# A change to a kernel

A Trainium2 kernel in Tile. Each change is traced through the code before it is run; then its result is given, and at the end why.

## The inputs

From the reference program:

~~~python
D_MODEL = 1024
BATCH = 1
SEQ = 512
DEPTH = 1
D_MIX = D_MODEL
GLA_HEADS = 4
GLA_DV = D_MIX // 2 // GLA_HEADS
GLA_DK = GLA_DV // 2
GLA_LOWRANK = 16
GLA_TAU = 16.0
GLA_CHUNK = 64
SWA_HEADS = 8
SWA_KV_HEADS = 2
SWA_HD = (D_MIX - GLA_HEADS * GLA_DV) // SWA_HEADS
SWA_WINDOW = 128
D_FF = 2816
CONV_K = 3
EPS = 1e-6
GLA_Q = GLA_HEADS * GLA_DK
GLA_K = GLA_HEADS * GLA_DK
GLA_V = GLA_HEADS * GLA_DV
GLA_R = GLA_HEADS * GLA_DV
SWA_Q = SWA_HEADS * SWA_HD
SWA_K = SWA_KV_HEADS * SWA_HD
SWA_V = SWA_KV_HEADS * SWA_HD
SPLITS = (GLA_Q, GLA_K, GLA_V, GLA_R, GLA_LOWRANK, SWA_Q, SWA_K, SWA_V)
P_IN = sum(SPLITS)
DEPTH_2 = 2
CHUNK = 64
Q_BLOCK = 128
N_A_LAYERS = DEPTH_2 // 2
N_B_LAYERS = DEPTH_2 - N_A_LAYERS
CONV_WIDTH = 31
D_FF_2 = 4 * D_MODEL
N_HEADS = 8
QK_NOPE_DIM = 128
QK_ROPE_DIM = 64
QK_HEAD_DIM = QK_NOPE_DIM + QK_ROPE_DIM
V_HEAD_DIM = 128
Q_LORA_RANK = 384
KV_LORA_RANK = 256
ROPE_BASE = 10000.0
RMS_EPS = 1e-6
LN_EPS = 1e-5
def setup_inputs(seed=0):
    out = dict(first_inputs(seed))
    for name, value in second_inputs(seed + 1).items():
        if name != "x":
            out[name + "_2"] = value
    return out
def setup_inputs(seed=0):
    import zlib
    import numpy as np
    out = dict(_drawn_inputs(seed))
    spreads = {}
    factors = {'mix_norm': 3.714,
     'b_alpha': 4.248,
     'gla_norm': 7.533,
     'q_norm': 8.0,
     'k_norm': 8.0,
     'sinks': 46.592,
     'ffn_norm': 5.154,
     'conv_b': 4.861,
     'conv_b_pw1_2': 22.92,
     'mla_q_norm_g_2': 14.218,
     'mix_pre_g_2': 4.415,
     'mix_post_g_2': 6.663,
     'ffn_pre_g_2': 5.66,
     'ffn_post_g_2': 6.447,
     'conv_b_dw_2': 8.0,
     'conv_ln_g_2': 7.412,
     'conv_ln_b_2': 8.0,
     'conv_b_pw2_2': 8.0,
     'kv_in_g_2': 4.255,
     'kv_norm_g_2': 5.19}
    for name, (base, spread) in spreads.items():
        noise = np.random.default_rng([zlib.crc32(name.encode()), seed]).standard_normal(out[name].shape)
        drawn = base * np.exp(spread * noise) if base else spread * noise
        out[name] = __import__('jax').numpy.asarray(drawn.astype(out[name].dtype))
    for name, factor in factors.items():
        out[name] = (out[name] * factor).astype(out[name].dtype)
    return out
~~~

## The kernel

This version passes the check below. Parts that the changes do not touch are left out, as marked.

~~~python
from contextlib import ExitStack
from types import SimpleNamespace
import numpy as np
import concourse.bass as bass
import concourse.tile as tile
from concourse import mybir
F32 = mybir.dt.float32
F32R = mybir.dt.float32r
I32 = mybir.dt.int32
BF16 = mybir.dt.bfloat16
AF = mybir.ActivationFunctionType
ALU = mybir.AluOpType
AX = mybir.AxisListType
P = 128
L = 512
D = 1024
NB = 4
KT = 8
EPS = 1e-6
LN_EPS = 1e-5
CW = 31
MSCALE = 192.0 ** -0.5
NEG = -1e30
CONV_PE = [1, 3, 5, 6, 7]
CONV_DVE = [0, 2, 4]
PV = {}
# ... lines 27 to 33 left out
PV_W = _n
RV = {n: i for i, n in enumerate((
# ... lines 36 to 38 left out
CN = {}
# ... lines 40 to 45 left out
CN_W = _n
class First:
    def __init__(self, b, src, e):
        self.b, self.src, self.e = b, src, e
    def early(self):
        self.w1 = self.b.weights(self.src[:, 2:4], spare=True)
    def before(self):
        self.w0 = self.b.weights(self.src[:, 0:2])
    def tasks(self, xs, rs):
        return []
    def units(self, xs):
        b, e, ws = self.b, self.e, [self.w0, self.w1]
        ps = [b.pa(), b.pa(), b.pst(), b.pb()]
        for i, ns in enumerate((slice(0, 256), slice(256, 512))):
            yield 0, [f"{e}xs{2 * i}", f"{e}xs{2 * i + 1}"]
            if i == 1:
                b.ready = [b.weights(self.src[:, a:a + 2], pin=True) for a in (4, 6)]
            for j in range(4):
                b.mm_a(ps[j], ws[j // 2], j % 2, xs, ns)
                yield 2.6, []
        b.first = (ps[:2], ps[2:])
class End:
    def before(self):
        pass
    def units(self, xs):
        yield 0, []
class Builder:
    def __init__(self, ctx, tc, t, out, dbg=None, upto=99):
# ... lines 74 to 78 left out
        pool = lambda name, bufs, **k: ctx.enter_context(tc.tile_pool(name=name, bufs=bufs, **k))
        self.pc = pool("pc", 1)
        self.pw = pool("pw", 3)
        self.px = pool("px", 10)
        self.pk = pool("pk", 8)
        self.pg = pool("pg", 2)
        self.ps = pool("ps", 24)
        psum = bass.MemoryType.PSUM
        self.qa = pool("qa", 2, space=psum)
        self.qb = pool("qb", 2, space=psum)
        self.qt = pool("qt", 3, space=psum)
        self.qs = pool("qs", 1, space=psum)
    def name(self, s="t"):
        self.cnt += 1
        return f"{s}{self.cnt}"
    def x8(self, shape=(P, 4, L), dt=F32R):
        return self.px.tile(list(shape), dt, tag="x8", name=self.name("x"))
    def k4(self, shape=(P, D), dt=F32):
        return self.pk.tile(list(shape), dt, tag="k4", name=self.name("q"), bufs=3)
    def k2(self, shape=(P, L), dt=F32):
        return self.pk.tile(list(shape), dt, tag="k2", name=self.name("k"))
    def sl(self, shape, dt=F32):
        return self.ps.tile(list(shape), dt, tag="w", name=self.name("s"), bufs=2)
    def sm(self, n):
        tag, bufs = ("s", 24) if n <= 12 else ("sl", 4)
        return self.ps.tile([P, n], F32, tag=tag, name=self.name("s"), bufs=bufs)
    def pa(self, shape=(P, L)):
        return self.qa.tile(list(shape), F32, tag="a", name=self.name("pa"))
    def pb(self, shape=(P, L)):
        return self.qb.tile(list(shape), F32, tag="b", name=self.name("pb"))
    def pt(self, shape=(P, L)):
        return self.qt.tile(list(shape), F32, tag="t", name=self.name("pt"))
    def pst(self, shape=(P, L)):
        return self.qs.tile(list(shape), F32, tag="st", name=self.name("pst"))
    def load(self, src):
        raw = self.pw.tile(list(src.shape), F32, tag="raw", name=self.name("wr"), bufs=2)
        self.nc.sync.dma_start(out=raw, in_=src)
        return raw
    def weights(self, src, spare=False, pin=False):
        nc = self.nc
        raw = self.load(src)
        shape = list(src.shape)
        if spare:
            hi, lo = self.x8(shape), self.x8(shape)
        else:
            hi = self.pw.tile(shape, F32R, tag="hi", name=self.name("wh"))
            lo = self.pw.tile(shape, F32R, tag="lo", name=self.name("wl"))
        a = nc.scalar.activation(out=hi, in_=raw, func=AF.Copy)
        b = nc.vector.tensor_tensor(out=lo, in0=raw, in1=hi.bitcast(F32), op=ALU.subtract)
        if pin:
            self.tc.keep_in_program_order(a)
            self.tc.keep_in_program_order(b)
        return hi, lo
    def weights_by(self, src):
        nc = self.nc
        raw = self.pw.tile(list(src.shape), F32, tag="raw", name=self.name("wr"), bufs=2)
        hi = self.pw.tile(list(src.shape), F32R, tag="hi", name=self.name("wh"))
        lo = self.pw.tile(list(src.shape), F32R, tag="lo", name=self.name("wl"))
        for k in range(src.shape[1]):
            nc.sync.dma_start(out=raw[:, k], in_=src[:, k])
            self.split(raw[:, k], hi[:, k], lo[:, k])
        return hi, lo
    def next_weights(self, src):
        return self.ready.pop(0) if self.ready else self.weights(src)
    def split(self, src, hi, lo):
        self.nc.scalar.activation(out=hi, in_=src, func=AF.Copy)
        self.nc.vector.tensor_tensor(out=lo, in0=src, in1=hi.bitcast(F32), op=ALU.subtract)
    def mm3(self, out, lh, ll, rh, rl, first, last):
        mm = self.nc.tensor.matmul
        mm(out=out, lhsT=lh, rhs=rh, start=first, stop=False)
        mm(out=out, lhsT=lh, rhs=rl, start=False, stop=False)
        mm(out=out, lhsT=ll, rhs=rh, start=False, stop=last)
    def new_xs(self, n=2):
        return [(self.x8(), self.x8()) for _ in range(n)]
    def mm_a(self, ps, w, j, x, ns=slice(0, L), nk=KT):
        for kt in range(nk):
            xh, xl = x[kt // 4]
            self.mm3(ps[:, ns], w[0][:, j, kt, :], w[1][:, j, kt, :], xh[:, kt % 4, ns], xl[:, kt % 4, ns], kt == 0, kt == nk - 1)
    def mm_a2(self, w, x):
        ps = [self.pa(), self.pa()]
        for j in range(2):
            self.mm_a(ps[j], w, j, x)
        return ps
    def first_a(self, src, e=""):
        return First(self, src, e)
    def chains(self, name, ssq, xs, rs, post=None, e=""):
        nc = self.nc
        G = []
        def chain(blk):
            yield 0, [f"{e}A{blk}"]
            if not G:
                G.append(self.row(name))
            ss = ssq[blk]
            if post is not None:
                ss = self.post_block(blk, post(blk), ss)
            r = self.rstd2(ss)
            rs.append(r)
            hn = [self.k2(), self.k2()]
            for hf in range(2):
                nc.vector.scalar_tensor_tensor(out=hn[hf], in0=self.hs(blk, hf), scalar=r, in1=G[0][:, hf * L:(hf + 1) * L],
                                               op0=ALU.mult, op1=ALU.mult)
            self.sig(f"{e}T{blk}", 7.0 if post else 3.0)
            yield 0, [f"{e}T{blk}"]
            if not xs:
                xs.extend(self.new_xs())
            for hf in range(2):
                self.to_xs(hn[hf], xs[hf:hf + 1], blk)
            self.sig(f"{e}xs{blk}", 1.8)
            yield 0.9, []
        return [chain(blk) for blk in range(NB)]
    def last_units(self, units, nxt, xs, e=""):
        for i, (blk, hf) in enumerate(units):
            if hf == 1:
                self.sig(f"{e}A{blk}", 1.4)
            if i == 0:
                nxt.before()
            yield 2.6, []
        yield from nxt.units(xs)
    def mm_b(self, xg, src, evac, blk_outer=False, after=None):
        for _ in self.mm_b_units(xg, src, evac, blk_outer, after):
            pass
    def weights_b(self, src, hf):
        n = src.shape[1] // D
        return self.weights(src[:, hf * n * L:(hf + 1) * n * L].rearrange("p (k c) -> p k c", c=L))
    def mm_b_units(self, xg, src, evac, blk_outer=False, after=None, w=None):
        n = src.shape[1] // D
        w = w or [self.weights_b(src, hf) for hf in range(2)]
        if blk_outer:
            order = [(blk, hf) for blk in range(NB) for hf in range(2)]
        else:
            order = [(blk, hf) for hf in range(2) for blk in range(NB)]
        for blk, hf in order:
            ts = slice(blk * P, (blk + 1) * P)
            ps = self.pb()
            for k in range(n):
                self.mm3(ps, xg[0][:, k, ts], xg[1][:, k, ts], w[hf][0][:, k, :], w[hf][1][:, k, :], k == 0, k == n - 1)
            evac(blk, hf, ps)
            if after is not None and hf == 1:
                after(blk)
            yield blk, hf
    def newton(self, c, v, scale, bias):
        nc = self.nc
        r, a = self.sm(1), self.sm(1)
        nc.scalar.activation(out=r, in_=v, func=AF.Ln, scale=scale, bias=bias)
        nc.scalar.activation(out=r, in_=r, func=AF.Exp, scale=-0.5)
        nc.vector.tensor_scalar(out=a, in0=r, scalar1=c, scalar2=r, op0=ALU.mult, op1=ALU.mult)
        nc.vector.scalar_tensor_tensor(out=r, in0=a, scalar=1.5, in1=r, op0=ALU.add, op1=ALU.mult)
        return r
    def rstd(self, ss, d, eps):
        c = self.sm(1)
        self.nc.vector.tensor_scalar(out=c, in0=ss, scalar1=-0.5 / d, scalar2=-0.5 * eps, op0=ALU.mult, op1=ALU.add)
        return self.newton(c, ss, 1.0 / d, self.eps[eps])
    def rstd2(self, ss, d=D):
        nc = self.nc
        v, c, c2 = self.sm(1), self.sm(1), self.sm(1)
        nc.vector.tensor_scalar(out=v, in0=ss[0], scalar1=1.0 / d, scalar2=EPS, op0=ALU.mult, op1=ALU.add)
        nc.vector.tensor_scalar(out=c, in0=ss[0], scalar1=-0.5 / d, scalar2=-0.5 * EPS, op0=ALU.mult, op1=ALU.add)
        nc.vector.scalar_tensor_tensor(out=c2, in0=ss[1], scalar=-0.5 / d, in1=c, op0=ALU.mult, op1=ALU.add)
        return self.newton(c2, ss[1], 1.0 / d, v)
    def table(self):
        self.tc.keep_in_program_order(self.nc.scalar.preload_act_table_set("natural_log_exp_and_others"))
# ... lines 240 to 242 left out
        r, c, hi, ps = r[:n], c[:n], hi[:n], ps[:n]
# ... lines 244 to 252 left out
    def spread(self, r, i):
        ps = self.pt()
        rows = slice(32 * i, 32 * i + 32)
        for k, part in enumerate(r):
            self.nc.tensor.matmul(out=ps, lhsT=self.sel[rows], rhs=part[rows], start=k == 0, stop=k == 1)
        return ps
    def rsqrt(self, v, n):
        nc = self.nc
        y, c, a = self.sm(n), self.sm(n), self.sm(n)
        nc.vector.tensor_scalar(out=y.bitcast(I32), in0=v.bitcast(I32), scalar1=1, scalar2=None, op0=ALU.logical_shift_right)
        nc.vector.tensor_scalar(out=y.bitcast(I32), in0=y.bitcast(I32), scalar1=-1.0, scalar2=float(0x5F3759DF),
                                op0=ALU.mult, op1=ALU.add)
        nc.vector.tensor_scalar(out=c, in0=v, scalar1=-0.5, scalar2=None, op0=ALU.mult)
        for _ in range(3):
            nc.vector.tensor_tensor(out=a, in0=y, in1=y, op=ALU.mult)
            nc.vector.tensor_tensor(out=a, in0=a, in1=c, op=ALU.mult)
            nc.vector.scalar_tensor_tensor(out=y, in0=a, scalar=1.5, in1=y, op0=ALU.add, op1=ALU.mult)
        return y
    def row(self, name, n=D):
        g = self.pg.tile([P, n], F32, tag="g", name=self.name("g"))
        i = RV[name]
        self.nc.sync.dma_start(out=g, in_=self.t["rvec"][i:i + 1, 0:n].to_broadcast([P, n]))
        return g
    def sumsq(self, src, n=D):
        ss = self.sm(1)
        j = self.k2((P, n), BF16)
        self.nc.scalar.activation(out=j, in_=src, func=AF.Square, accum_out=ss)
        return ss
    def to_xs(self, hn, dst, blk):
        nc = self.nc
        i = 0
        for hi, lo in dst:
            m = hi.shape[1]
            pt = self.pt((P, m, P))
            for k in range(m):
                nc.tensor.transpose(pt[:, k, :], hn[:, i * P:(i + 1) * P], self.ident)
                i += 1
            ts = slice(blk * P, (blk + 1) * P)
            self.split(pt, hi[:, :, ts], lo[:, :, ts])
    def hs(self, blk, hf):
        return self.h[:, blk, hf * L:(hf + 1) * L]
    def norm_block(self, blk, g):
        r = self.rstd2([self.sumsq(self.hs(blk, hf), L) for hf in range(2)])
        hn = [self.k2(), self.k2()]
        for hf in range(2):
            self.nc.vector.scalar_tensor_tensor(out=hn[hf], in0=self.hs(blk, hf), scalar=r, in1=g[:, hf * L:(hf + 1) * L],
                                                op0=ALU.mult, op1=ALU.mult)
        return hn
    def post_block(self, blk, mg, ss):
        r = self.rstd2(ss)
        out = []
        for hf in range(2):
            self.nc.vector.scalar_tensor_tensor(out=self.hs(blk, hf), in0=mg[hf], scalar=r, in1=self.hs(blk, hf),
                                                op0=ALU.mult, op1=ALU.add)
            out.append(self.sumsq(self.hs(blk, hf), L))
        return out
# ... lines 309 to 327 left out
    def sig(self, name, lat=0.0):
        self.sigs.append((name, lat))
    def acc_tiles(self):
        a = [self.x8((P, 2, D), F32) for _ in range(2)]
        return [a[blk // 2][:, blk % 2, :] for blk in range(NB)]
    def add_to(self, dst, ps):
        self.nc.vector.tensor_tensor(out=dst, in0=dst, in1=ps, op=ALU.add)
    def h_add(self, blk, hf, ps):
        self.add_to(self.hs(blk, hf), ps)
    def h_add_ss(self, ssq):
        def f(blk, hf, ps):
            self.add_to(self.hs(blk, hf), ps)
            ssq.setdefault(blk, []).append(self.sumsq(self.hs(blk, hf), L))
        return f
    def dump(self, key, ap):
        if key in self.dbg:
            self.nc.sync.dma_start(out=self.dbg[key], in_=ap)
    def setup(self):
        nc, t = self.nc, self.t
        self.h = self.pc.tile([P, NB, D], F32, name="h")
        for hf in range(2):
            nc.sync.dma_start(out=self.hs(0, hf), in_=t["x"][0:P, hf * L:(hf + 1) * L])
        self.cst = self.pc.tile([P, CN_W], F32, name="cst")
# ... lines 351 to 353 left out
        self.sel = self.pc.tile([P, P], F32R, name="sel")
        e = self.pc.tile([P, 2], F32, name="eps")
# ... lines 356 to 358 left out
        self.ones = self.pc.tile([P, 64], F32, name="ones")
        nc.vector.memset(self.ones, 1.0)
        self.table()
    def setup_late(self):
        nc, t = self.nc, self.t
        nc.sync.dma_start(out=self.cst[:, P:], in_=t["cst"][:, P:])
        self.causal = self.pc.tile([P, P], I32, name="causal")
        nc.sync.dma_start(out=self.causal, in_=t["causal"])
        pv = self.pc.tile([P, PV_W], F32, name="pv")
        nc.sync.dma_start(out=pv, in_=t["pvec"])
        self.v = {n: pv[:, a:a + w] for n, (a, w) in PV.items()}
        nc.scalar.activation(out=self.sel, in_=self.c["sel"], func=AF.Copy)
    def load_x(self, blk):
        self.nc.sync.dma_start(out=self.h[:, blk, :], in_=self.t["x"][blk * P:(blk + 1) * P, :])
    def wide(self, name):
        k = self.k2()
        self.nc.sync.dma_start(out=k, in_=self.t[name])
        return k
    def block1_mix(self, first):
# ... lines 378 to 381 left out
        swab = self.k4((P, 8, 256), BF16)
        gv = self.x8((P, NB, L), F32)
        sv = self.k2((P, NB, P))
        glr = self.sl((P, NB, 16))
        wa2 = self.sl((16, 256))
        sinks, qkn = self.sm(8), self.sm(1)
        rmask = self.k2()
        def late():
            self.setup_late()
            nc.sync.dma_start(out=wa2, in_=t["w_alpha2"])
            nc.sync.dma_start(out=rmask, in_=t["rmask"])
            i = RV["sinks"]
            nc.sync.dma_start(out=sinks, in_=t["rvec"][i:i + 1, 0:8].to_broadcast([P, 8]))
            stage = self.x8((P, 8, 256), F32)
            nc.sync.dma_start(out=stage, in_=t["swab"])
            nc.scalar.activation(out=swab, in_=stage, func=AF.Copy)
            nc.vector.scalar_tensor_tensor(out=qkn, in0=self.v["q_norm"], scalar=0.125, in1=self.v["k_norm"], op0=ALU.mult, op1=ALU.mult)
        X = {"xs": []}
        ssq = {}
        def dense():
            hn = [self.norm_block(0, gm)]
            for blk in range(NB):
                for hf in range(2):
                    self.to_xs(hn[blk][hf], xs[hf:hf + 1], blk)
# ... lines 406 to 409 left out
                if blk < 3:
                    hn.append(self.norm_block(blk + 1, gm))
                ts = slice(blk * P, (blk + 1) * P)
                for half in range(2):
                    ps = self.pb()
                    cs = slice(half * 328, half * 328 + 328)
                    for kt in range(KT):
                        wh, wl = wv[kt // 3]
                        xh, xl = xs[kt // 4]
                        self.mm3(ps[:, :328], xh[:, kt % 4, ts], xl[:, kt % 4, ts], wh[:, kt % 3, cs], wl[:, kt % 3, cs],
                                 kt == 0, kt == KT - 1)
                    if half == 0:
                        nc.scalar.activation(out=gv[:, blk, 0:328], in_=ps[:, :328], func=AF.Copy)
                    else:
                        nc.scalar.activation(out=gv[:, blk, 328:512], in_=ps[:, :184], func=AF.Copy)
                        nc.vector.tensor_copy(sv[:, blk, :], ps[:, 184:312])
                        nc.vector.tensor_copy(glr[:, blk, :], ps[:, 312:328])
# ... lines 427 to 429 left out
            self.sig("v", 0.8)
            gkq = X["gkq"] = self.x8((P, 4, L), F32)
            sk = X["sk"] = self.k2()
            sq = X["sq"] = self.x8((P, 4, L), F32)
            heads = [sk] + [sq[:, i, :] for i in range(4)]
            w = None
            for i in range(13):
                if i % 2 == 0:
                    w = self.weights(t["w1a"][:, i:min(i + 2, 13)], spare=i == 0)
                ps = self.pa()
                self.mm_a(ps, w, i % 2, xs)
                if i < 4:
                    nc.scalar.activation(out=gkq[:, i, :], in_=ps, func=AF.Copy)
                    self.sig(f"gkq{i}", 0.8)
                elif i < 9:
                    nc.scalar.activation(out=heads[i - 4], in_=ps, func=AF.Copy)
                    q = X[f"sqr{i - 4}"] = self.k2()
                    nc.scalar.activation(out=q, in_=ps, func=AF.Square)
                    self.sig(f"sqr{i - 4}", 1.4)
                else:
                    if i == 9:
                        X["gr"] = self.x8((P, 4, L), F32)
                    nc.scalar.activation(out=X["gr"][:, i - 9, :], in_=ps, func=AF.Copy)
                    if i == 12:
                        self.sig("gr", 0.8)
# ... lines 455 to 457 left out
            for _ in self.mm_b_units(X["og"], t["w_out"][:, 0:4 * D], self.h_add):
                yield 2.6, []
            yield 0, [f"ow{n}" for n in range(NB)]
            yield from self.last_units(self.mm_b_units(X["ow"], t["w_out"][:, 4 * D:8 * D], self.h_add_ss(ssq), True), first, X["xs"])
        def gates():
# ... lines 463 to 476 left out
        def glr_t():
            yield 0, ["v"]
            ps = self.pt((16, L))
            for blk in range(NB):
                nc.tensor.transpose(ps[:, blk * P:(blk + 1) * P], glr[:, blk, :], self.ident)
            X["glrT"] = self.k2((16, L))
            nc.vector.tensor_copy(X["glrT"], ps)
            X["S"] = self.x8((P, 2, 8, P), F32)
            self.sig("glrT", 0.8)
            yield 0.4, []
        def gla_pair(p):
# ... lines 488 to 512 left out
            yield 0.9, [f"kd{p}"]
            ptk = self.pt((P, NB, P))
            for blk in range(NB):
                nc.tensor.transpose(ptk[:, blk, :], e[:, blk * P:(blk + 1) * P], self.ident)
            kT = self.k2((P, NB, P))
            nc.scalar.activation(out=kT, in_=ptk, func=AF.Copy)
            self.sig(f"kT{p}", 0.8)
            yield 0.45, [f"kT{p}"]
            S = Sall[:, p]
            cs = [self.pt((P, 4, P)), self.pt((P, 4, P))]
            for par in range(2):
                rows = slice(64 * par, 64 * par + 64)
                for n in range(par, 7, 2):
                    for hh in range(2):
# ... lines 527 to 529 left out
            for n in range(7):
                c_ = cs[n % 2][:, n // 2, :]
                if n == 0:
                    nc.vector.tensor_copy(S[:, 1, :], c_)
                else:
                    nc.vector.scalar_tensor_tensor(out=S[:, n + 1, :], in0=S[:, n, :], scalar=dc[:, n:n + 1], in1=c_,
                                                   op0=ALU.mult, op1=ALU.add)
            self.sig(f"S{p}", 2.8)
            yield 1.6, []
        def gla_head(hd):
            p, hh = hd // 2, hd % 2
            rows = slice(64 * hh, 64 * hh + 64)
            yield 0, [f"qe{p}"]
            gkq = X["gkq"]
            ke, qe = gkq[rows, p, :], gkq[rows, 2 + p, :]
            pA = self.pt((P, NB, P))
            for blk in range(NB):
                ts = slice(blk * P, (blk + 1) * P)
                nc.tensor.matmul(out=pA[:, blk, :], lhsT=ke[:, ts], rhs=qe[:, ts], start=True, stop=True)
            A = self.k2((P, NB, P))
            nc.vector.tensor_tensor(out=A.bitcast(I32), in0=pA.bitcast(I32),
                                    in1=self.causal.unsqueeze(1).to_broadcast([P, NB, P]), op=ALU.bitwise_and)
            self.sig(f"GA{hd}", 1.0)
            yield 0.9, [f"GA{hd}", f"S{p}"]
            po = self.pt((P, L))
            for blk in range(NB):
                nc.tensor.matmul(out=po[:, blk * P:(blk + 1) * P], lhsT=gv[:, blk, hd * P:(hd + 1) * P], rhs=A[:, blk, :],
                                 start=blk == 0, stop=False, skip_group_check=True)
            for n in range(1, 8):
                cs_ = slice(n * 64, (n + 1) * 64)
                nc.tensor.matmul(out=po[:, cs_], lhsT=X["S"][rows, p, n, :], rhs=qe[:, cs_], start=False, stop=n == 7,
                                 skip_group_check=True)
            if "ogl" not in X:
                X["ogl"] = self.x8((P, 4, L), F32)
            nc.scalar.activation(out=X["ogl"][:, hd, :], in_=po, func=AF.Copy)
            X["nh"] = X.get("nh", 0) + 1
            if X["nh"] == 4:
# ... lines 567 to 571 left out
        def gla_norm():
            yield 0, ["q"]
            ps = self.pst()
            for i in range(4):
                nc.tensor.matmul(out=ps[32 * i:32 * i + 32, :], lhsT=self.ones[:, 0:32], rhs=X["q"][i], start=True, stop=True)
            X["r1"] = self.rstd_wide(ps, P, P, EPS)
            self.sig("r1", 5.0)
            yield 0.9, []
# ... lines 580 to 601 left out
        def swa_block(n, wait):
            yield 0, [f"sn{i}" for i in range(4)] + wait
            sk, sq = X["sk"], X["sq"]
            k0 = 0 if n == 0 else 1
            w = 128 + 128 * k0
            qs = slice(n * P, (n + 1) * P)
            ks = slice((n - k0) * P, (n + 1) * P)
            mx = self.sm(8)
            s = self.x8((P, 8, 256), F32)
            for kv in range(2):
                rows = slice(64 * kv, 64 * kv + 64)
                for g2 in range(2):
                    pss = self.pt((P, 2, 256))
# ... lines 615 to 637 left out
            for kb in range(k0 + 1):
                pTs = []
                for kv in range(2):
# ... lines 641 to 644 left out
                    if kv == 0:
                        nc.scalar.activation(out=pT, in_=pp, func=AF.Copy)
                    else:
                        nc.vector.tensor_copy(pT, pp)
                    pTs.append(pT)
# ... lines 650 to 659 left out
        self.run([glr_t(), gla_pair(0), gla_pair(1), gla_norm(), swa_norm(), gates()] + [gla_head(i) for i in range(4)]
                 + [swa_block(n, [f"s{n - 1}"] if n else []) for n in range(NB)]
                 + self.chains("ffn_norm", ssq, X["xs"], []) + [dense()])
        self.dump("h1", self.h)
        return X["xs"]
    def block1_ffn(self, xs, name, first):
# ... lines 666 to 669 left out
        def conv3(ps, i):
            ua, c = self.k2((P, L + 2)), self.k2()
            nc.gpsimd.memset(ua[:, 0:2], 0.0)
            nc.scalar.activation(out=ua[:, 2:], in_=ps, func=AF.Copy)
            nc.scalar.activation(out=c, in_=ps, func=AF.Identity, scale=cw[:, 3 * i + 2:3 * i + 3], bias=cb[:, i:i + 1])
            nc.vector.scalar_tensor_tensor(out=c, in0=ua[:, 1:L + 1], scalar=cw[:, 3 * i + 1:3 * i + 2], in1=c, op0=ALU.mult, op1=ALU.add)
            nc.vector.scalar_tensor_tensor(out=c, in0=ua[:, 0:L], scalar=cw[:, 3 * i:3 * i + 1], in1=c, op0=ALU.mult, op1=ALU.add)
            return c
        def up(gi):
            hids[gi] = hid = self.new_xs(1)[0]
            for s, j in enumerate(groups[gi]):
                ps = self.first[j] if gi == 0 else self.mm_a2(self.next_weights(t["w_up"][:, 2 * j:2 * j + 2]), xs)
                a = conv3(ps[0], j)
                nc.scalar.activation(out=a, in_=a, func=AF.Silu)
                b = conv3(ps[1], 22 + j)
                nc.vector.tensor_tensor(out=b, in0=a, in1=b, op=ALU.mult)
                self.split(b, hid[0][:, s, :], hid[1][:, s, :])
        def down(gi, evac, last=False):
            js = groups[gi]
            return self.mm_b_units(hids.pop(gi), t["w_down"][:, js[0] * D:(js[-1] + 1) * D], evac, last)
# ... lines 690 to 700 left out
    def conformer(self, xs, name, nfirst):
# ... lines 702 to 704 left out
        wv = self.v["wv"].rearrange("p (c a) -> p c a", c=len(CONV_DVE))
        cv = [self.x8((P, 4, L), F32) for _ in range(2)]
        cvs = [cv[c // 4][:, c % 4, :] for c in range(8)]
        def conv_pe(c, u):
            j = CONV_PE.index(c)
            R = [self.x8((P, 2, 540), F32) for _ in range(2)]
            R = [R[i // 2][:, i % 2, :] for i in range(4)]
# ... lines 712 to 718 left out
            def mm(n0, n1):
                for s in range(8):
                    for i in range(4):
                        nc.tensor.matmul(out=ps[32 * i:32 * i + 32, n0:n1], lhsT=dg[:, 8 * i + s, :],
                                         rhs=R[i][:, 4 * s + n0:4 * s + n1], start=s == 0, stop=s == 7)
                nc.scalar.activation(out=cvs[c][:, n0:n1], in_=ps[:, n0:n1], func=AF.Identity, bias=self.v["b_dw"][:, c:c + 1])
            return mm
        def conv_dve(c, u):
            j = CONV_DVE.index(c)
            acc = [cvs[c], self.k2()]
            for k in range(CW):
# ... lines 730 to 733 left out
                elif k == 1:
                    nc.vector.tensor_scalar(out=a, in0=i, scalar1=wv[:, j, k:k + 1], scalar2=None, op0=ALU.mult)
                else:
                    nc.vector.scalar_tensor_tensor(out=a, in0=i, scalar=wv[:, j, k:k + 1], in1=a, op0=ALU.mult, op1=ALU.add)
                yield
# ... lines 739 to 741 left out
        for c in range(8):
            ps = self.first[c] if c < 2 else self.mm_a2(self.next_weights(t["w_pw1"][:, 2 * c:2 * c + 2]), xs)
            sg = self.k2()
            nc.scalar.activation(out=sg, in_=ps[1], func=AF.Sigmoid, bias=b1[:, 8 + c:9 + c])
# ... lines 746 to 751 left out
            if c in CONV_DVE:
                dve.append(conv_dve(c, u))
            else:
                pe.append(conv_pe(c, u))
            for _ in range(13):
# ... lines 757 to 762 left out
        def ln_pair(p):
# ... lines 764 to 766 left out
            for b in range(2):
                ts = slice((2 * p + b) * P, (2 * p + b + 1) * P)
                st = self.sm(12)
                for g in range(2):
                    pt = self.pa((P, 4, P)) if b == 0 else self.pt((P, 4, P))
                    for i in range(4):
                        nc.tensor.transpose(pt[:, i, :], cv[g][:, i, ts], self.ident)
                    pts[b, g] = pt.rearrange("p a b -> p (a b)")
                    nc.vector.bn_stats(out=st[:, 6 * g:6 * g + 6], in_=pts[b, g])
# ... lines 776 to 782 left out
            for g in range(2):
                for b in range(2):
                    k = xn[b, g] = self.k2()
                    if b == 0:
                        nc.scalar.activation(out=k, in_=pts[b, g], func=AF.Identity, scale=r[:, b:b + 1], bias=m[:, b:b + 1])
                    else:
                        nc.vector.tensor_scalar(out=k, in0=pts[b, g], scalar1=r[:, b:b + 1], scalar2=m[:, b:b + 1],
                                                op0=ALU.mult, op1=ALU.add)
            self.sig(f"xn{p}", 7.0)
            yield 1.8, [f"xn{p}"]
            t2 = slice(2 * p * P, (2 * p + 2) * P)
            for g in range(2):
                for i0 in (0, 2):
# ... lines 796 to 807 left out
                self.table()
            yield 1.8, []
        bb = self.row("b_pw2")
        acc = self.acc_tiles()
        w2 = t["w_pw2"]
        def rest():
            w = [self.weights_b(w2[:, 0:4 * D], hf) for hf in range(2)]
            for p in range(2):
                for m in pe:
                    m(256 * p, 256 * p + 256)
                    if m is pe[-1]:
                        self.sig(f"cv{p}", 1.0)
                    yield 3.7, []
            cs = lambda hf: slice(hf * L, (hf + 1) * L)
            units = self.mm_b_units(ys[0], w2[:, 0:4 * D], lambda blk, hf, ps: nc.vector.tensor_tensor(
                out=acc[blk][:, cs(hf)], in0=ps, in1=bb[:, cs(hf)], op=ALU.add), True, w=w)
            nfirst.early()
            yield 0, ["ys00"]
            for blk, hf in units:
                yield 2.6, (["ys01"] if (blk, hf) == (1, 1) else [])
            yield 0, ["ys10", "ys11"]
            gp = self.row("mix_post0")
            yield from self.last_units(self.mm_b_units(ys[1], w2[:, 4 * D:8 * D], self.acc_ss(acc, ssq, mg, gp), True), nfirst, nx)
        ssq, mg, nx = {}, {}, []
        self.run([ln_pair(p) for p in range(2)] + self.chains(name, ssq, nx, [], mg.get) + [rest()])
        self.dump("cv", cv[0])
        return nx
    def acc_ss(self, acc, ssq, mg, g):
        def f(blk, hf, ps):
            cs = slice(hf * L, (hf + 1) * L)
            a = acc[blk][:, cs]
            self.add_to(a, ps)
            ssq.setdefault(blk, []).append(self.sumsq(a, L))
            k = self.k2()
            self.nc.gpsimd.tensor_tensor(out=k, in0=a, in1=g[:, cs], op=ALU.mult)
            mg.setdefault(blk, []).append(k)
        return f
    def ffn(self, layer, xs, name=None, nxt=None):
        nc, t = self.nc, self.t
        w1, w2 = t[f"w_ff1_{layer}"], t[f"w_ff2_{layer}"]
        acc = self.acc_tiles()
        hids = {}
        def up(gi):
            hids[gi] = hid = self.new_xs(1)[0]
            for c in range(2):
                ps = self.first[c] if gi == 0 else self.mm_a2(self.next_weights(w1[:, 4 * gi + 2 * c:4 * gi + 2 * c + 2]), xs)
                for s in range(2):
                    hi, lo = hid[0][:, 2 * c + s, :], hid[1][:, 2 * c + s, :]
                    r = self.k2()
                    nc.scalar.activation(out=r, in_=ps[s], func=AF.Relu)
                    nc.scalar.activation(out=hi, in_=r, func=AF.Square)
                    nc.vector.tensor_tensor(out=r, in0=r, in1=r, op=ALU.mult)
                    nc.vector.tensor_tensor(out=lo, in0=r, in1=hi.bitcast(F32), op=ALU.subtract)
        def init(blk, hf, ps):
            nc.vector.tensor_copy(acc[blk][:, hf * L:(hf + 1) * L], ps)
        def more(blk, hf, ps):
            self.add_to(acc[blk][:, hf * L:(hf + 1) * L], ps)
        def final(blk):
            yield 0, [f"A{blk}"]
            r = self.rstd2(ssq[blk])
            for hf in range(2):
                cs = slice(hf * L, (hf + 1) * L)
                o = mg[blk][hf]
                nc.vector.scalar_tensor_tensor(out=o, in0=o, scalar=r, in1=self.hs(blk, hf), op0=ALU.mult, op1=ALU.add)
                nc.sync.dma_start(out=self.out[blk * P:(blk + 1) * P, cs], in_=o)
        up(0)
        for gi in range(1, 8):
            up(gi)
            if gi == 7 and nxt:
                nxt.early()
            self.mm_b(hids.pop(gi - 1), w2[:, 4 * (gi - 1) * D:4 * gi * D], more if gi > 1 else init)
        gpost = self.row(f"ffn_post{layer}")
        ssq, mg, nx, rs = {}, {}, [], []
        units = self.mm_b_units(hids.pop(7), w2[:, 28 * D:32 * D], self.acc_ss(acc, ssq, mg, gpost), True)
        if nxt is None:
            self.run([final(blk) for blk in range(NB)] + [self.last_units(units, End(), nx)])
        else:
            self.run(self.chains(name, ssq, nx, rs, mg.get) + nxt.tasks(nx, rs) + [self.last_units(units, nxt, nx)])
    def mla(self, name, nfirst):
        nc, t = self.nc, self.t
        rows = self.k4((P, 640))
        gkv, gq = rows[:, 0:256], rows[:, 256:640]
        rope = self.k2()
        ckv_t = self.x8((P, 4, L))
        ckv = [(ckv_t[:, 0:2, :], ckv_t[:, 2:4, :])]
        X = {}
        rs = []
        def lora(x, wget, n):
            def f(blk):
                ts = slice(blk * P, (blk + 1) * P)
                ps = self.pb((P, n))
                for kt in range(KT):
                    wh, wl = wget(kt)
                    xh, xl = x[kt // 4]
                    self.mm3(ps, xh[:, kt % 4, ts], xl[:, kt % 4, ts], wh, wl, kt == 0, kt == KT - 1)
                return ps
            return f
        def lora_norm(nm, ps, n, g, blk):
            r = self.rstd(self.sumsq(ps, n), n, EPS)
            cn = self.k2((P, n))
            nc.vector.scalar_tensor_tensor(out=cn, in0=ps, scalar=r, in1=g, op0=ALU.mult, op1=ALU.mult)
            X[nm, blk] = cn
            self.sig(f"{nm}{blk}", 3.5)
        def lora_t(nm, dst, blk):
            yield 0, [f"{nm}{blk}"]
            self.to_xs(X[nm, blk], dst(), blk)
            self.sig(f"{nm}T{blk}", 1.6)
            yield 0.4, []
        xq = []
        def xq_norm(blk, wait):
            yield 0, wait
            if not xq:
                xq.extend(self.new_xs())
                X["g"] = self.row("mix_pre1")
            g = X["g"]
            hn = [self.k2(), self.k2()]
            for hf in range(2):
                nc.vector.scalar_tensor_tensor(out=hn[hf], in0=self.hs(blk, hf), scalar=rs[0][blk], in1=g[:, hf * L:(hf + 1) * L],
                                               op0=ALU.mult, op1=ALU.mult)
            self.sig(f"hn{blk}", 1.5)
            yield 0, [f"hn{blk}"]
            for hf in range(2):
                self.to_xs(hn[hf], xq[hf:hf + 1], blk)
            self.sig(f"xq{blk}", 2.0)
            yield 0.9, []
        def early():
            for nm, a, n in (("kv_lora", 0, 256), ("q_lora", 256, 384)):
                i = RV[nm]
                nc.sync.dma_start(out=rows[:, a:a + n], in_=t["rvec"][i:i + 1, 0:n].to_broadcast([P, n]))
            nc.sync.dma_start(out=rope, in_=t["rope"])
            X["wkr"] = self.weights(t["w_kr"], True)
        def before():
            X["wdkv"] = self.weights(t["w_dkv"])
        def dense(xk):
            wdkv, wkr = X["wdkv"], X["wkr"]
            yield 0, ["xs0"]
            f = lora(xk, lambda kt: (wdkv[0][:, kt, :], wdkv[1][:, kt, :]), 256)
            for blk in range(NB):
                lora_norm("ck", f(blk), 256, gkv, blk)
                if blk == 1:
                    self.sig("go")
                yield 2.6, ([f"xs{blk + 1}"] if blk < 3 else [])
            ps = self.pa()
            self.mm_a(ps, wkr, 0, xk)
            X["T"] = self.k2()
            nc.vector.tensor_tensor(out=X["T"], in0=ps, in1=rope, op=ALU.mult)
            self.sig("T", 1.0)
            wdq = [self.weights(t["w_dq"][:, 4 * a:4 * a + 4, :], pin=True) for a in range(2)]
            X["cq"] = [(self.x8((P, 3, L)), self.x8((P, 3, L)))]
            yield 5.2, ["xq0"]
            f = lora(xq, lambda kt: (wdq[kt // 4][0][:, kt % 4, :], wdq[kt // 4][1][:, kt % 4, :]), 384)
            for blk in range(NB):
                lora_norm("cq", f(blk), 384, gq, blk)
                yield 3.9, ([f"xq{blk + 1}"] if blk < 3 else [])
        def krope():
            yield 0, ["T"]
            ps = self.pt()
            nc.tensor.matmul(out=ps, lhsT=self.c["perm"], rhs=X["T"], start=True, stop=True)
            kr = X["kr"] = self.k4((P, 2, L), F32R)
            self.split(ps, kr[:, 0, :], kr[:, 1, :])
            yield 0.9, []
        os = []
        ssq, mg, nx = {}, {}, []
        def proj(hd):
            if hd % 4 == 0:
                yield 0, ([f"ckT{i}" for i in range(4)] if hd == 0 else [])
                wuv = self.weights(t["w_uv"][:, :, hd * P:(hd + 4) * P])
                v = X["v", hd // 4] = self.x8((P, NB, L), F32)
                for blk in range(NB):
                    ps = self.pa()
                    for k in range(2):
                        ts = slice(blk * P, (blk + 1) * P)
                        self.mm3(ps, ckv[0][0][:, k, ts], ckv[0][1][:, k, ts], wuv[0][:, k, :], wuv[1][:, k, :], k == 0, k == 1)
                    nc.scalar.activation(out=v[:, blk, :], in_=ps, func=AF.Copy)
                    yield 1.3, []
            if hd == 0:
                X["wuk"] = self.weights(t["w_uk"])
            if hd % 2 == 0:
                X["wuq"] = self.weights(t["w_uq"][:, 2 * hd:2 * hd + 4])
            kq = self.x8()
            kn, qn = (kq[:, 0, :], kq[:, 1, :]), (kq[:, 2, :], kq[:, 3, :])
            qr_ = self.k4((P, 2, L), F32R)
            qr = (qr_[:, 0, :], qr_[:, 1, :])
            ps = self.pa()
            self.mm_a(ps, X["wuk"], hd, ckv, nk=2)
            self.split(ps, *kn)
            yield 1.3, ([f"cqT{i}" for i in range(4)] if hd == 0 else [])
            cq, wuq = X["cq"], X["wuq"]
            ps = self.pa()
            self.mm_a(ps, wuq, 2 * (hd % 2), cq, nk=3)
            nc.scalar.activation(out=qn[0], in_=ps, func=AF.Copy, scale=MSCALE)
            nc.vector.scalar_tensor_tensor(out=qn[1], in0=ps, scalar=MSCALE, in1=qn[0].bitcast(F32), op0=ALU.mult, op1=ALU.subtract)
            yield 1.95, []
            ps = self.pa()
            self.mm_a(ps, wuq, 2 * (hd % 2) + 1, cq, nk=3)
            T = self.k2()
            nc.vector.scalar_tensor_tensor(out=T, in0=ps, scalar=MSCALE, in1=rope, op0=ALU.mult, op1=ALU.mult)
            self.split(T, *qr)
            X[hd] = (kn, qn, qr)
            self.sig(f"hd{hd}", 2.0)
            yield 1.95, []
        def attend(hd, qt):
            yield 0, [f"hd{hd}"]
            kn, qn, qr = X[hd]
            kr, v = X["kr"], X["v", hd // 4]
            w = P * (qt + 1)
            wn = max(w, 256)
            qs = slice(qt * P, (qt + 1) * P)
            sc = self.pb()
            self.mm3(sc[:, :wn], qn[0][:, qs], qn[1][:, qs], kn[0][:, :wn], kn[1][:, :wn], True, False)
            nc.tensor.matmul(out=sc[:, w - 64:w], lhsT=self.c["mrow"][0:1, :], rhs=self.ones[0:1, :], start=False, stop=False,
                             skip_group_check=True)
            self.mm3(sc[:, :wn], qr[0][:, qs], qr[1][:, qs], kr[:, 0, :wn], kr[:, 1, :wn], False, True)
            nm, dn, rd = self.sm(1), self.sm(1), self.sm(1)
            nc.vector.tensor_reduce(out=nm, in_=sc[:, :w], axis=AX.X, op=ALU.max, negate=True)
            pr = self.k2()
            nc.scalar.activation(out=pr[:, :w], in_=sc[:, :w], func=AF.Exp, bias=nm, accum_out=dn)
            nc.vector.reciprocal(out=rd, in_=dn)
            nc.vector.tensor_scalar(out=pr[:, :w], in0=pr[:, :w], scalar1=rd, scalar2=None, op0=ALU.mult)
            self.sig(f"pr{hd}{qt}", 2.6)
            yield 0.1 + wn * 2.55e-3, [f"pr{hd}{qt}"]
            pp_ = self.pt()
            for k in range(qt + 1):
                nc.tensor.transpose(pp_[:, k * P:(k + 1) * P], pr[:, k * P:(k + 1) * P], self.ident)
            pT = self.k2()
            if qt % 2:
                nc.scalar.activation(out=pT[:, :w], in_=pp_[:, :w], func=AF.Copy)
            else:
                nc.vector.tensor_copy(pT[:, :w], pp_[:, :w])
            self.sig(f"pT{hd}{qt}", 1.0)
            yield 0.11 * (qt + 1), [f"pT{hd}{qt}"]
            if ("po", hd) not in X:
                X["po", hd] = self.pst()
                X["n", hd] = 0
            po = X["po", hd]
            for k in range(qt + 1):
                nc.tensor.matmul(out=po[:, qs], lhsT=v[:, k, (hd % 4) * P:(hd % 4 + 1) * P], rhs=pT[:, k * P:(k + 1) * P],
                                 start=k == 0, stop=k == qt)
            X["n", hd] += 1
            if X["n", hd] == 4:
                if hd % 4 == 0:
                    os.append(self.new_xs(1)[0])
                self.split(po, os[-1][0][:, hd % 4, :], os[-1][1][:, hd % 4, :])
                self.sig(f"os{hd}", 1.5)
            yield 0.22 * (qt + 1), []
        def heads():
            for hd in range(8):
                if hd >= 2:
                    yield 0, [f"os{hd - 2}"]
                yield from proj(hd)
        def out(xk):
            yield from dense(xk)
            yield from heads()
            yield 0, [f"os{i}" for i in range(4)]
            X["gp"] = self.row("mix_post1")
            nfirst.early()
            for _ in self.mm_b_units(os[0], t["w_o"][:, 0:4 * D], first):
                yield 2.6, []
            yield 0, [f"os{i}" for i in range(4, 8)]
            yield from self.last_units(self.mm_b_units(os[1], t["w_o"][:, 4 * D:8 * D], self.acc_ss(X["acc"], ssq, mg, X["gp"]), True),
                                       nfirst, nx, "z")
        def first(blk, hf, ps):
            if "acc" not in X:
                X["acc"] = self.acc_tiles()
            nc.vector.tensor_copy(X["acc"][blk][:, hf * L:(hf + 1) * L], ps)
        def tasks(xk, r):
            rs.append(r)
            return ([krope()] + [lora_t("ck", lambda: ckv, blk) for blk in range(NB)]
                    + [xq_norm(blk, ["go"] if blk == 0 else [f"hn{blk - 1}"]) for blk in range(NB)]
                    + [lora_t("cq", lambda: X["cq"], blk) for blk in range(NB)]
                    + [attend(hd, qt) for hd in range(8) for qt in range(4)]
                    + self.chains(name, ssq, nx, [], mg.get, "z"))
        return SimpleNamespace(early=early, before=before, tasks=tasks, units=out, nx=nx)
    def build(self):
        t = self.t
        self.setup()
        ffn = [self.first_a(t["w_ff1_0"]), self.first_a(t["w_ff1_1"], "z")]
        xs = self.block1_mix(self.first_a(t["w_up"]))
        xs = self.block1_ffn(xs, "mix_pre0", self.first_a(t["w_pw1"]))
        self.dump("h2", self.h)
        xs = self.conformer(xs, "ffn_pre0", ffn[0])
        self.dump("h3", self.h)
        mla = self.mla("ffn_pre1", ffn[1])
        self.ffn(0, xs, "kv_in", mla)
        self.dump("h5", self.h)
        self.ffn(1, mla.nx)
def _constants():
    f = np.float32
    i = np.arange(P)
    c = {}
    c["ident"] = np.eye(P, dtype=f)
    s, q = i[:, None], i[None, :]
    causal = np.where((s // 64 == q // 64) & (s <= q), np.int32(-1), np.int32(0)).astype(np.int32)
    inv = (f(1.0) / (f(10000.0) ** (np.arange(0, 64, 2, dtype=f) / f(64)))).astype(f)
    ang = (np.arange(L, dtype=f)[:, None] * inv[None, :]).astype(f)
    cos, sin = np.cos(ang).T.astype(f), np.sin(ang).T.astype(f)
    rope = np.concatenate([cos, cos, -sin, sin], axis=0)
    rmask = np.broadcast_to((np.arange(L) % 64 != 0).astype(f), (P, L))
    c["dmask"] = (i[:, None] % 32 == np.arange(32)[None, :]).astype(f)
    c["bones"] = (i[:, None] // 64 == np.arange(32)[None, :] // 16).astype(f)
    c["sel"] = (i[:, None] % 32 == 16 * (i[None, :] // 64)).astype(f)
    c["perm"] = (i[:, None] % 64 == i[None, :] % 64).astype(f)
    c["mrow"] = np.broadcast_to(np.where(i < 64, f(NEG), f(0.0)), (P, P))
    cst = np.concatenate([c[n] for n in CN], axis=1)
    dist = (P + np.arange(P)[:, None] - np.arange(256)[None, :]).astype(f)
    ok = (dist >= 0) & (dist < P)
    swab = np.stack([np.where(ok, -(f(2.0) ** f(-(h + 1))) * dist, f(-3e38)) for h in range(8)], axis=1).astype(f)
    return {n: np.ascontiguousarray(v) for n, v in (("cst", cst), ("causal", causal), ("rope", rope), ("rmask", rmask), ("swab", swab))}
def _arrange(x):
    cat = np.concatenate
    def tiles(w):
        k, c = w.shape
        return w.reshape(k // P, P, c // P, P).transpose(1, 2, 0, 3)
    def rows(w):
        k, c = w.shape
        return w.reshape(k // P, P, c).transpose(1, 0, 2)
    def groups(w, ns):
        out, i = [], 0
        for n in ns:
            out.append(w[i * P:(i + n) * P].reshape(n, P, 2, L).transpose(1, 2, 0, 3).reshape(P, n * D))
            i += n
        return cat(out, axis=1)
    def cols(v):
        return v.reshape(-1, P).T
    a = {"x": x["x"][0]}
    w = x["w_in"][0]
    gq, gk, gv, gr, glr, sq, sk, sv = np.split(w, np.cumsum([256, 256, 512, 512, 16, 512, 128]), axis=1)
    sq = sq.reshape(D, 2, 4, 64).transpose(0, 2, 1, 3).reshape(D, 512)
    a["w1v"] = rows(cat([gv, sv, glr], axis=1))
    a["w1a"] = tiles(cat([gk, gq, sk, sq, gr], axis=1))
    a["w_alpha2"] = x["w_alpha2"][0]
# ... lines 1139 to 1151 left out
    a["w_kr"] = tiles(cat([kr, kr[:, 32:], kr[:, :32]], axis=1))
    a["w_uv"] = rows(x["kv_w_uv_2"])
    a["w_uk"] = tiles(x["kv_w_uk_2"])
    uq = x["mla_w_uq_2"][0].reshape(384, 8, 192)
# ... lines 1156 to 1161 left out
    pv = {
        "gla_norm": cols(x["gla_norm"][0]), "b_alpha": cols(x["b_alpha"][0]),
        "q_norm": np.tile(x["q_norm"][0], 2)[:, None], "k_norm": np.tile(x["k_norm"][0], 2)[:, None],
# ... lines 1165 to 1180 left out
def kernel(**inputs):
    import concourse.bacc as bacc
    from concourse.bass_utils import run_bass_kernel_spmd
    nc = bacc.Bacc("TRN2", target_bir_lowering=False, num_devices=1)
    arrays = _arrange({n: np.asarray(v) for n, v in inputs.items()})
    arrays.update(_constants())
    t = {n: nc.dram_tensor(f"in_{n}_dram", v.shape, mybir.dt.from_np(v.dtype), kind="ExternalInput").ap() for n, v in arrays.items()}
    out = nc.dram_tensor("out_0_dram", (L, D), F32, kind="ExternalOutput").ap()
    with tile.TileContext(nc) as tc, ExitStack() as ctx:
        Builder(ctx, tc, t, out).build()
    r = run_bass_kernel_spmd(nc, [{f"in_{n}_dram": v for n, v in arrays.items()}], core_ids=[0])
    return r.results[0]["out_0_dram"].reshape(1, L, D)
~~~

## The check

Each version is built for the chip and then run in the instruction-level simulator with its race detector on. The run must end, and the outputs must be finite and agree with the reference within bounds. A version can fail by a data race, a semaphore race, a deadlock, NaN or inf, wrong values, a read of memory that it has not written, or a refusal by the build. The simulator fills memory that was never written with NaN and refuses most reads of bytes that still belong to an earlier tile. Tile gives a tile its slot at its first write; tiles of one tag take their slots in the order in which the code first writes them, while other ready work may be reordered; a deadlock over slots is found when the kernel is built.

## Change 1, to the kernel above

~~~diff
--- before.py
+++ after.py
@@ -938,6 +938,7 @@
             X["wkr"] = self.weights(t["w_kr"], True)
         def before():
             X["wdkv"] = self.weights(t["w_dkv"])
+            X["wuv"] = self.weights(t["w_uv"][:, :, 0:4 * P])
         def dense(xk):
             wdkv, wkr = X["wdkv"], X["wkr"]
             yield 0, ["xs0"]
@@ -968,17 +969,23 @@
             yield 0.9, []
         os = []
         ssq, mg, nx = {}, {}, []
+        def values(hd, blk):
+            if blk == 0:
+                X["v", hd // 4] = self.x8((P, NB, L), F32)
+            ps, wuv = self.pa(), X["wuv"]
+            for k in range(2):
+                ts = slice(blk * P, (blk + 1) * P)
+                self.mm3(ps, ckv[0][0][:, k, ts], ckv[0][1][:, k, ts], wuv[0][:, k, :], wuv[1][:, k, :], k == 0, k == 1)
+            nc.scalar.activation(out=X["v", hd // 4][:, blk, :], in_=ps, func=AF.Copy)
+        def values0(blk):
+            yield 0, [f"ckT{blk}"]
+            values(0, blk)
+            yield 1.3, []
         def proj(hd):
-            if hd % 4 == 0:
-                yield 0, ([f"ckT{i}" for i in range(4)] if hd == 0 else [])
-                wuv = self.weights(t["w_uv"][:, :, hd * P:(hd + 4) * P])
-                v = X["v", hd // 4] = self.x8((P, NB, L), F32)
+            if hd == 4:
+                X["wuv"] = self.weights(t["w_uv"][:, :, hd * P:(hd + 4) * P])
                 for blk in range(NB):
-                    ps = self.pa()
-                    for k in range(2):
-                        ts = slice(blk * P, (blk + 1) * P)
-                        self.mm3(ps, ckv[0][0][:, k, ts], ckv[0][1][:, k, ts], wuv[0][:, k, :], wuv[1][:, k, :], k == 0, k == 1)
-                    nc.scalar.activation(out=v[:, blk, :], in_=ps, func=AF.Copy)
+                    values(hd, blk)
                     yield 1.3, []
             if hd == 0:
                 X["wuk"] = self.weights(t["w_uk"])
@@ -1075,6 +1082,7 @@
             return ([krope()] + [lora_t("ck", lambda: ckv, blk) for blk in range(NB)]
                     + [xq_norm(blk, ["go"] if blk == 0 else [f"hn{blk - 1}"]) for blk in range(NB)]
                     + [lora_t("cq", lambda: X["cq"], blk) for blk in range(NB)]
+                    + [values0(blk) for blk in range(NB)]
                     + [attend(hd, qt) for hd in range(8) for qt in range(4)]
                     + self.chains(name, ssq, nx, [], mg.get, "z"))
         return SimpleNamespace(early=early, before=before, tasks=tasks, units=out, nx=nx)
~~~

### Trace

1. The diff, in order.
   - `before()` gains `X["wuv"] = self.weights(t["w_uv"][:, :, 0:4 * P])`. Touches tags `raw` (2 slots), `hi` and `lo` (3 each).
   - `values(hd, blk)` is new: an `x8` tile for v at blk 0, a `pa` tile, six matmuls, one ACT copy.
   - `values0(blk)` is new: a task gated by `ckT{blk}`.
   - `proj` loses `yield 0, [ckT0..ckT3]` for head 0 and its v loop there. Head 4 keeps a load and the loop, through `values`.
   - `tasks` gains four `values0` entries between the `cq` transposes and the attends.

2. Shapes and operands. The slice `[:, :, 0:512]` gives `(P, 2, 512)` fp32, 4 KiB per partition. `weights_b` already puts `(P, 4, 512)`, 8 KiB, under the same tags, so no slot grows. In `values`, lhsT is `ckv[0][0][:, k, ts]` (128x128), rhs is `wuv[0][:, k, :]` (128x512), and the output is one 2 KiB bank. The flags run start at k=0 and stop at k=1, one group per `pa` tile. ACT reads PSUM and writes fp32 SBUF, which the Trainium skill's PSUM page allows. The operands are the removed loop's, under new names.

3. Do the `hi` slots run out at `before()`? `last_units` calls it at i=0, after the first `next` on `mm_b_units` has made two weight pairs: hf0 in slot 0, hf1 in slot 1. Then wdkv takes slot 2. wuv is the fourth, and must wait for a release. With `blk_outer` true the order is (0,0), (0,1) ... (3,0), (3,1), so hf0 is free after unit (3,0). Those matmuls need `pb` slots, which `acc_ss` frees by `add_to` on DVE (its sumsq and multiply read acc, not PSUM). None of this reads wuv. wuv's ACT and DVE splits are not pinned, so ready evacuations may go ahead of them. The wait ends on its own. `raw` frees as soon as each split has read it.

4. Do the pinned `wdq` loads close a cycle with wuv's longer life? They come after the four ck blocks and the wkr matmul. At that point: slot 0 wuv, slot 1 hf1 (finished after (3,1)), slot 2 wdkv. wdq0 takes slot 1. wdq1 needs wdkv or wuv to go. wdkv's last reader is ck block 3, traced earlier. Its `pb` tile is read by sumsq and `scalar_tensor_tensor`, also traced earlier, and its xs3 input is gated by the wait on `xs3`. So the pinned ACT instruction waits only on earlier work; no cycle there.

5. wuk and wuq. In `proj(0)` the holders are wuv, wdq0, wdq1. The wdq readers are all traced by the end of `dense`, so wuk and wuq(0) can follow them. wuq for head 2 needs one more release: wuv, whose last reader is `values0(3)`, or wuq(0), whose readers are heads 0 and 1. Head 2 begins after `os0`, which needs the attends of head 0. Should slots instead rotate, wuk would wait for wuv, hence for `values0(3)`, which needs only ckv, a `pa` slot and the v tile. A cycle would need `values0(3)` traced after `proj(0)`'s own `pa` tile; step 6 covers that order.

6. Is the removed `ckT` wait needed? `proj(0)` now goes straight to `self.mm_a(ps, X["wuk"], hd, ckv, nk=2)`, which reads all 512 columns of both halves of ckv. If a `lora_t("ck", blk)` were traced later than this, the read would see unwritten bytes.
   - ck3 is signalled with latency 3.5 in dense's first loop.
   - After it come yields of 2.6, then 5.2 with `["xq0"]`, then 3.9 four times, with xq1, xq2, xq3 waited on.
   - xq3 needs the chain `hn0`, `hn1`, `hn2`, `hn3`, each 1.5, then its transposes. The `ck` transposes stand ahead of the `xq_norm` tasks in the list, and ck3's 3.5 expires well inside the roughly 20 units of main work.
   
   So ckT3 should be traced before `proj(0)`. `run` itself (in the left-out lines 309 to 327) decides this, so the printed code makes it strongly likely but does not force it. The same holds for `values0(3)`, gated by `ckT3` with latency 1.6, still ahead of the last 3.9 yields.

7. Is v written before the attends read it? `attend(0, qt)` starts after `hd0`, which ends `proj(0)`. Between them lies the wait `cqT0..cqT3`. The cq values are signalled in the second dense loop, after all ck values, and cqT tasks stand behind ckT tasks. The `values0` entries stand ahead of the attends. `X["v", 0]` is made by blk 0; `values0(1)` indexes it and needs the earlier task first, which ckT0 before ckT1 and list order give. `attend` takes `X["v", hd // 4]` after its `hd` wait, and Tile's tracking orders the ACT copy before the PE read.

8. The `x8` tag, 10 slots. Before dense: acc 2, hid7 2, wkr 2, ckv 1, nx 2, making 9. v may now be first written before xq or cq. Then v makes 10, and xq (2) and cq (2) need four: hid7 and acc, whose last readers lie in `last_units`, traced before dense. With wkr 2, ckv 1, nx 2, v 1, xq 2, cq 2 the count is 10. `kq` then waits on nx or wkr, both last read by the ck blocks and the `wkr` matmul, traced earlier. Could v's wait for acc or hid7 hold up something those depend on? Their readers are the down-projection's matmuls, adds, sumsq and gpsimd multiplies, none of which reads v.

9. The `pa` tag, 2 slots. `values` fills and evacuates its tile before yielding; dense's `ps = self.pa()` with `mm_a` and its DVE multiply likewise sit between yields. No tile is held across a yield, so interleaving leaves no half-open group. The accumulations sit in separate banks.

10. Head 4. `X["wuv"]` is rebound only at head 4, after `os2`; all `values0` calls have run. `values(4, blk)` uses the new pair and `X["v", 1]`, while head 3's pending attends keep `X["v", 0]`. The weight columns are `4P:8P`, and `(hd % 4) * P` selects the head. Values match the old ones.

11. Weighing. No certain fault was found. The riskiest new access is head 0's wuk matmul reading ckv without the `ckT` wait; it is covered by the 5.2 and 3.9 yields and the xq waits, with `run` unseen. Next is wuv's slot life across the pinned wdq loads, closed by wdkv's readers being traced before them. The forecast is a pass; a failure would most likely be a slot deadlock or an unwritten read.

Verdict before the run: it passes the check (chance of passing: 77 in 100).

### Result

The version deadlocked.

~~~text
DeadlockException: Deadlock detected!
Tile wr1424_9202 (needed by I-9203, InstDMACopy from kernel.py::115) is waiting for a slot of tag 'raw' of pool 'pw' (bufs=2); all of that tag's slots are held by wr1379_8986, wr1382_8992.
Tile x1339_8773 (needed by I-8850, InstTensorTensor from kernel.py::145) is waiting for a slot of tag 'x8' of pool 'px' (bufs=10); all of that tag's slots are held by x1185_8191, x1186_8192, x1271_8533, x1272_8534, x1273_8535, x1274_8536, x1336_8770, x1337_8771, x1338_8772, x985_6491.
Tile pa1376_8951 (needed by I-8952, InstMatmult from kernel.py::148) is waiting for a slot of tag 'a' of pool 'qa' (bufs=2); all of that tag's slots are held by pa1358_8856, pa1359_8864.
Tile pt1387_9000 (needed by I-9001, InstMatmult from kernel.py::288) is waiting for a slot of tag 't' of pool 'qt' (bufs=3); all of that tag's slots are held by pt1354_8844, pt1362_8884, pt1373_8940.
Tile g2092_12905 (needed by I-12906, InstDMACopy from kernel.py::274) is waiting for a slot of tag 'g' of pool 'pg' (bufs=2); all of that tag's slots are held by g1703_10270, g1773_10578.
If the tiles on a line above must be live at the same time, raise bufs= for their tag or give some of them another tag.
  line 1197, in kernel: with tile.TileContext(nc) as tc, ExitStack() as ctx:
~~~

## Trying a fix

The `x8` line shows the second half of `xq`, `x1339_8773`, without a slot: `wkr` (2), `xk` (4), `ckv_t` (1) and three `xq` tiles make ten. Step 8 counts `new_xs()` as two tiles, but it makes four. The matmul of `wkr` would free slots, but change 1 lets `values0` run ahead of it, on `ckT` alone. Counting names back from `wr1379_8986`, `pa1358_8856` and `pa1359_8864` are the tiles of `values0(0)` and `values0(1)`, and `pa1376_8951` is that of `values0(2)`. Their ACT copies write v, an `x8` tile that queues behind `x1339_8773`. So v waits for `xq`, `xq` for `wkr`, and the `wkr` matmul for a `pa` slot that v's copies would free. A repair must trace the `wkr` matmul first. The signal `T` already marks that point, so `values0` can wait for it and stay a filler task; more slots would only widen the queues.

~~~diff
--- before.py
+++ after.py
@@ -979,5 +979,5 @@
             nc.scalar.activation(out=X["v", hd // 4][:, blk, :], in_=ps, func=AF.Copy)
         def values0(blk):
-            yield 0, [f"ckT{blk}"]
+            yield 0, [f"ckT{blk}", "T"]
             values(0, blk)
             yield 1.3, []
~~~

The `wkr` matmul now takes its `pa` tile before any values tile, so `wkr` and `xk` can free six `x8` slots. Then `ckv_t`, `xq`, v and `cq` need eight of ten. The pinned `wdq` splits take the slots of `hf1` and `wdkv`, whose readers are traced earlier. The risk is the left-out `run`: the four tasks must still be traced before head 0's attends, with one 5.2 and four 3.9 yields left for them. That seems ample. Chance of passing: 85 in 100.

The patched version passed the check.

The run confirms that making `values0` wait for `T` ends the deadlock; the patched version was not run on a chip. It cures the fault and keeps the early load and the filler tasks, giving up v's overlap with the ck blocks. "A repair must trace the `wkr` matmul first" and "more slots would only widen the queues" are too strong. Taking the `values` tiles from another PSUM tag, or, if SBUF had room for them, two more `x8` slots, one for `x1339_8773` and one for v, would also break this cycle. Neither was built, and the four PSUM pools already hold all eight banks, so another tag would have to lend or share its banks. Also, `x1339_8773` is only the `lo` tile of the second half of `xq`; its `hi` tile is one of the three that have slots.

## Why change 1 failed

The rule that decides the case is the check's: tiles of one tag are first written in the order in which the code writes them. A tile later in that order cannot go round an earlier one that has no slot, even when its own inputs are ready. Two tags then suffice for a cycle, since a PSUM tile stays held until its evacuation has somewhere to write.

Before the change, v's loop stood in `proj`, which `out` enters only after `dense`. The `wkr` product was therefore traced ahead of every v tile in both tags.

On a chip. The build stops while the instructions are being ordered, so no program exists and nothing reaches a chip.

The trace in hindsight. Step 8 went wrong: "With wkr 2, ckv 1, nx 2, v 1, xq 2, cq 2 the count is 10." It took a `new_xs()` call as one pair, and its earlier sum of 9 is likewise 11. The recount shows that `xq` cannot be fully written until the `wkr` product has run, and v stands behind it.

Step 9, "No tile is held across a yield", took the traced evacuation for a finished one: the copy out of `pa` cannot run while v has no slot. Step 5 went wrong in the same way: "A cycle would need `values0(3)` traced after `proj(0)`'s own `pa` tile" leaves out that the v tile may itself wait for the `wkr` product. Steps 8 and 9 were never joined, though `values0(blk)` is gated by `ckT{blk}`, which opens during the ck blocks, ahead of the `wkr` product that shares tag `a`.

Step 4's claim of no cycle at the wdq loads is not refuted: the cycle closes without them. The unwritten read that step 6 weighed was not reported, and the patched version passes without restoring that wait before `proj(0)`.

To carry over. When a task that fills a scarce PSUM tag is moved ahead of another user of that tag, count the tiles of the evacuation's destination tag from the helper's return value, and check whether that destination, or a tile ahead of it in its tag, needs a slot which only the later user releases.
